# A change to a kernel

A Trainium2 kernel in Tile. Each change is traced through the code before it is run; then its result is given, and at the end why.

## The inputs

From the reference program:

~~~python
D_MODEL = 1024
BATCH = 1
SEQ = 512
DEPTH = 1
DN_HEADS = 4
DN_HEAD_DIM = 128
DN_WIDTH = DN_HEADS * DN_HEAD_DIM
CONV_WIDTH = 4
CHUNK = 64
SWA_HEADS = 8
SWA_KV_HEADS = 2
SWA_GROUP = SWA_HEADS // SWA_KV_HEADS
SWA_HEAD_DIM = 64
SWA_WIDTH = SWA_HEADS * SWA_HEAD_DIM
SWA_KV_WIDTH = SWA_KV_HEADS * SWA_HEAD_DIM
WINDOW = 128
MIX_WIDTH = DN_WIDTH + SWA_WIDTH
IN_SIZES = (3 * DN_WIDTH, DN_WIDTH, DN_HEADS, DN_HEADS, SWA_WIDTH, SWA_KV_WIDTH, SWA_KV_WIDTH)
IN_COLS = sum(IN_SIZES)
N_EXPERTS = 32
TOP_K = 4
D_FF = D_MODEL
SWIGLU_ALPHA = 1.702
SWIGLU_LIMIT = 7.0
MOE_BLOCK = 128
EPS = 1e-6
NEG = -1e30
kernel_name = 'hybrid_deltanet_swa_moe_adaln'
_drawn_inputs = setup_inputs
def setup_inputs(seed: int = 0) -> dict:
    key = jax.random.key(seed)
    ks = jax.random.split(key, 24)
    L = DEPTH
    def nrm(k, shape, scale):
        return jax.random.normal(k, shape, jnp.float32) * scale
    dt = jnp.exp(jax.random.uniform(ks[8], (L, DN_HEADS), jnp.float32,
                                    math.log(1e-3), math.log(1e-1)))
    return {
        'x': nrm(ks[0], (BATCH, SEQ, D_MODEL), 1.0),
        'c': nrm(ks[1], (BATCH, D_MODEL), 1.0),
        'w_ada': nrm(ks[2], (L, D_MODEL, 6 * D_MODEL), 0.5 * D_MODEL ** -0.5),
        'b_ada': nrm(ks[3], (L, 6 * D_MODEL), 0.02),
        'norm1_w': 1.0 + nrm(ks[4], (L, D_MODEL), 0.02),
        'w_in': nrm(ks[5], (L, D_MODEL, IN_COLS), D_MODEL ** -0.5),
        'conv_w': nrm(ks[6], (L, CONV_WIDTH, 3 * DN_WIDTH), CONV_WIDTH ** -0.5),
        'a_log': jnp.log(jax.random.uniform(ks[7], (L, DN_HEADS), jnp.float32, 1.0, 16.0)),
        'dt_bias': dt + jnp.log(-jnp.expm1(-dt)),
        'dn_norm_w': 1.0 + nrm(ks[9], (L, DN_HEAD_DIM), 0.02),
        'q_norm_w': 1.0 + nrm(ks[10], (L, SWA_HEAD_DIM), 0.02),
        'k_norm_w': 1.0 + nrm(ks[11], (L, SWA_HEAD_DIM), 0.02),
        'sinks': nrm(ks[12], (L, SWA_HEADS), 1.0),
        'w_out': nrm(ks[13], (L, MIX_WIDTH, D_MODEL), MIX_WIDTH ** -0.5),
        'norm2_w': 1.0 + nrm(ks[14], (L, D_MODEL), 0.02),
        'w_router': nrm(ks[15], (L, D_MODEL, N_EXPERTS), D_MODEL ** -0.5),
        'b_router': nrm(ks[16], (L, N_EXPERTS), 0.01),
        'w_up': nrm(ks[17], (L, N_EXPERTS, D_MODEL, 2 * D_FF), D_MODEL ** -0.5),
        'b_up': nrm(ks[18], (L, N_EXPERTS, 2 * D_FF), 0.01),
        'w_down': nrm(ks[19], (L, N_EXPERTS, D_FF, D_MODEL), D_FF ** -0.5),
        'b_down': nrm(ks[20], (L, N_EXPERTS, D_MODEL), 0.01),
    }
def setup_inputs(seed=0):
    import zlib
    import numpy as np
    out = dict(_drawn_inputs(seed))
    spreads = {}
    factors = {'norm1_w': 5.3,
     'dn_norm_w': 6.733,
     'q_norm_w': 8.0,
     'k_norm_w': 8.0,
     'sinks': 44.136,
     'norm2_w': 11.554,
     'b_router': 21.733,
     'b_up': 48.695,
     'b_down': 177.061}
    for name, (base, spread) in spreads.items():
        noise = np.random.default_rng([zlib.crc32(name.encode()), seed]).standard_normal(out[name].shape)
        drawn = base * np.exp(spread * noise) if base else spread * noise
        out[name] = jnp.asarray(drawn.astype(out[name].dtype))
    for name, factor in factors.items():
        out[name] = (out[name] * factor).astype(out[name].dtype)
    return out
~~~

## The kernel

This version passes the check below. Parts that the changes do not touch are left out, as marked.

~~~python
from collections import defaultdict
from contextlib import ExitStack
import numpy as np
import concourse.bass as bass
import concourse.tile as tile
from concourse import mybir
from concourse._compat import with_exitstack
F32 = mybir.dt.float32
F32R = mybir.dt.float32r
I32 = mybir.dt.int32
U32 = mybir.dt.uint32
AF = mybir.ActivationFunctionType
OP = mybir.AluOpType
AX = mybir.AxisListType
PSUM = bass.MemoryType.PSUM
DRAM = bass.MemoryType.DRAM
P = 128
D = 1024
T = 512
NT = T // P
KT = D // P
NE = 32
TOPK = 4
EPS = 1e-6
BIG = 1e33
RING = 3
RING2 = 9
RING3 = 3
RINGE = 1
OVQ = 17
THEN, THEN1 = 2, 6
RINGS = {"w": RING2, "r": RING, "v": RING3 - 1, "vy": 1, "e": RINGE}
SLACK = 0.1
CONV_END = "V"
PR = {"swa": 1, "conv": 5, "cend": 4, "in": 4, "late": 1, "z": 2, "load": 1, "yS": 7, "fin": 3, "rt": 4, "yT": 3, "rec": 1, "oout": 2}
UBANKS = 6
SLOT = 2048
ROWS = 640
CAP = 640
OVER = 128
SW = 256
NSTAT = 1
NB = [4] + [7, 5, 5, 4, 4, 4] + [3] * 9 + [2] * 14 + [1] * 2
NBMAX = max(NB)
SEQ = [4, 2, 3, 2, 4, 2, 2, 2, 3, 3, 3, 2, 4, 5, 2, 4, 3, 2, 2, 3, 2, 7, 2, 3, 3, 2, 5, 2, 2, 1, 3, 1]
ORDER = []
for _n in SEQ:
    ORDER.append(next(_r for _r in range(NE) if NB[_r] == _n and _r not in ORDER))
def _bonus(e):
    return np.where(e < NSTAT, 100000 * (NSTAT - e), 0)
LASTING = ("ID", "I64", "IOTA", "JADD64", "CAPR", "PIDX")
def _constants():
# ... lines 53 to 70 left out
    parts += [
# ... lines 72 to 81 left out
        ("KCOL", (NE - 1 - p % NE + _bonus(p % NE))[:, None]),
        ("CAPR", np.broadcast_to((32 * np.asarray(NB))[None, :], (P, NE))),
        ("RELM", np.where((rel >= 0) & (rel < 128), rel, BIG)),
    ]
# ... lines 86 to 93 left out
CST, COFF = _constants()
NLAST = sum(COFF[_n][1] for _n in LASTING)
def _ap(t, offset, dims):
    return bass.AP(tensor=t.tensor, offset=t.offset + offset, ap=[list(d) for d in dims])
class Flow:
    LAT = {"P": 0.12, "V": 0.2, "S": 0.2, "G": 0.2, "D": 2.5, "N": 0.0}
    def __init__(self, depth):
        self.depth, self.taken, self.back = depth, defaultdict(int), defaultdict(list)
        self.free, self.done, self.tasks, self.now = defaultdict(float), {}, [], 0.0
    def mark(self, *key):
        self.done[key] = self.now
    def give(self, *tags):
        for t in tags:
            self.back[t].append(self.now)
    def add(self, prio, gen):
        t = [prio, len(self.tasks), self.now, None, gen]
        self.tasks.append(t)
        self.step(t)
    def step(self, t):
        t[3] = next(t[4], None)
        while t[3] is not None and not isinstance(t[3][0], str):
            if not all(k in self.done for k in t[3]):
                return
            t[2] = max([t[2]] + [self.done[k] for k in t[3]])
            t[3] = next(t[4], None)
    def start(self, t):
        at = max(t[2], self.free[t[3][0][0]])
        for tag in t[3][2:]:
            n = self.taken[tag] - self.depth[tag]
            if n >= len(self.back[tag]):
                return None
            if n >= 0:
                at = max(at, sorted(self.back[tag])[n])
        return at
# ... lines 128 to 155 left out
def layer_kernel(ctx: ExitStack, tc: tile.TileContext, A, out, probe=None):
    nc = tc.nc
    V, S, G, TE = nc.vector, nc.scalar, nc.gpsimd, nc.tensor
    def see(name, ap):
        if probe is not None:
            probe(name, ap)
    def bc(ap, shape):
        return ap.to_broadcast(shape)
    const = ctx.enter_context(tc.tile_pool(name="const", bufs=1))
    ring = ctx.enter_context(tc.tile_pool(name="ring", reuse_waits="tile", bufs=RING))
    dram = ctx.enter_context(tc.tile_pool(name="dram", bufs=1, space=DRAM))
    def slot(name):
        return ring.tile([P, SLOT], F32, name=name, tag="r")
    mix = ExitStack()
    early = ExitStack()
    ce = early.enter_context(tc.tile_pool(name="ce", bufs=1, reuse_waits="tile"))
    me = early.enter_context(tc.tile_pool(name="me", reuse_waits="tile", bufs=2))
    first = ExitStack()
    ma = first.enter_context(tc.tile_pool(name="ma", reuse_waits="tile", bufs=3))
    mo = mix.enter_context(tc.tile_pool(name="mo", reuse_waits="tile", bufs=2, side="right"))
    mf = mix.enter_context(tc.tile_pool(name="mf", reuse_waits="tile", bufs=2, side="right"))
    mh = mix.enter_context(tc.tile_pool(name="mh", reuse_waits="tile", bufs=2, side="right"))
    mz = mix.enter_context(tc.tile_pool(name="mz", reuse_waits="tile", bufs=2, side="right"))
    ppD = mix.enter_context(tc.tile_pool(name="ppD", bufs=3, space=PSUM))
    ppO = mix.enter_context(tc.tile_pool(name="ppO", bufs=1, space=PSUM))
    ppS = mix.enter_context(tc.tile_pool(name="ppS", bufs=2, space=PSUM))
    ppA = mix.enter_context(tc.tile_pool(name="ppA", bufs=2, space=PSUM))
    def bank(tag, name):
        return {"a": ppA, "d": ppD, "s": ppS, "o": ppO}[tag].tile([P, 512], F32, name=name, tag=tag)
    def pool_of(tag):
        return {"z": mz, "h": mh, "oS": mo, "kv": mo}.get(tag, mf if tag in ("x", "cv", "sv", "hh") else me)
    def big(tag, name, bufs):
        return pool_of(tag).tile([P, 2048], F32, name=name, tag=tag, bufs=bufs)
    def wk(tag, name, bufs, n=T):
        return pool_of(tag).tile([P, n], F32, name=name, tag=tag, bufs=bufs)
# ... lines 191 to 193 left out
    cst = const.tile([P, NLAST], F32, name="cst")
    cse = ce.tile([P, CST.shape[1] - NLAST], F32, name="cse")
    def C(name, a=0, b=None):
        o, w = COFF[name]
        t, o = (cst, o) if o < NLAST else (cse, o - NLAST)
        return t[:, o + a:o + (w if b is None else b)]
# ... lines 200 to 216 left out
    small = ce.tile([P, 48], F32, name="small")
    for n, a, w in (("a_log", 0, 4), ("dt_bias", 4, 4), ("sinks", 8, 8), ("b_router", 16, 32)):
        G.dma_start(small[:, a:a + w], _ap(A[n], 0, [[0, P], [1, w]]))
    bada = me.tile([24, 256], F32, name="bada", bufs=1)
    G.dma_start(bada, b_ada.rearrange("o (r n) -> (o r) n", n=256))
    eps_t = ce.tile([P, 4], F32, name="eps_t")
# ... lines 223 to 225 left out
    TAGS = {"cv": 4, "hu": 3, "act": 3, "aT": 4}
    one = const.tile([P, 1], F32, name="one")
    V.memset(one, 1.0)
    def rsqrt(out_, in_, bias, scale):
        S.activation(out_, in_, AF.Ln, bias=bias, scale=scale)
        S.activation(out_, out_, AF.Exp, scale=-0.5)
    def rsqrt_exact(out_, in_, eps, scale, tmp):
        V.tensor_scalar(in_, in_, scale, eps, op0=OP.mult, op1=OP.add)
        S.activation(out_, in_, AF.Ln)
        S.activation(out_, out_, AF.Exp, scale=-0.5)
        V.tensor_tensor(tmp, out_, out_, op=OP.mult)
        V.scalar_tensor_tensor(tmp, tmp, -0.5, in_, op0=OP.mult, op1=OP.mult)
        V.scalar_tensor_tensor(out_, tmp, 1.5, out_, op0=OP.add, op1=OP.mult)
    cols = ce.tile([P, 83], F32, name="cols")
    def columns(t, a, n):
        ps = bank("d", "ps_rows")
        TE.transpose(ps[:, 0:n], t, ident[:n, :n])
        V.tensor_copy(cols[:, a:a + n], ps[:, 0:n])
    columns(rows0, 0, 8)
    state = {}
    def behind(late, early):
        tc.add_manual_dep(late.ins, early.ins.name,
                          mybir.DependencyInfo(mybir.DependencyClass.NoSync, mybir.DependencyReason.DATA), reason="order")
    def high(x_, hi):
        S.copy(hi.bitcast(F32R), x_)
    def low(x_, hi, lo, eng):
        eng.tensor_tensor(lo.bitcast(F32R), x_, hi, op=OP.subtract)
        return hi.bitcast(F32R), lo.bitcast(F32R)
    def split(x_, hi, lo, eng):
        high(x_, hi)
        return low(x_, hi, lo, eng)
    def mm3(acc, w, x_, start, stop):
        for q, (a, b) in enumerate(((0, 0), (0, 1), (1, 0))):
            TE.matmul(acc, lhsT=w[a], rhs=x_[b], start=start and q == 0, stop=stop and q == 2)
    cact = ce.tile([P, 8], F32, name="cact")
    def silu_c():
        S.activation(cact, cols[:, 0:8], AF.Exp, scale=-1.0)
        V.tensor_scalar(cact, cact, 1.0, None, op0=OP.add)
        V.reciprocal(cact, cact)
        V.tensor_tensor(cact, cact, cols[:, 0:8], op=OP.mult)
    rstd = ce.tile([P, 3, NT], F32, name="rstd")
    ss1 = ce.tile([P, 2, NT], F32, name="ss1")
# ... lines 268 to 286 left out
    sc1 = ce.tile([P, 2, 8], F32, name="sc1")
    a1 = ce.tile([P, 8], F32, name="a1")
# ... lines 289 to 292 left out
    def weigh(acc, w, k):
        if k:
            V.scalar_tensor_tensor(acc, w, cact[:, k:k + 1], acc, op0=OP.mult, op1=OP.add)
        else:
            V.tensor_scalar(acc, w, cact[:, 0:1], None, op0=OP.mult)
    zt = [big("z", "sw", 2) for _ in range(2)]
    swt = [t[:, :1536].rearrange("p (i n) -> p i n", n=768) for t in zt]
    av = ce.tile([P, NT, 8], F32, name="av")
# ... lines 301 to 304 left out
    def fetch(k):
        w = {0: lambda n: big("l1", n, 1), 4: slot}.get(k, lambda n: ma.tile([P, SLOT], F32, name=n, tag="a"))("wa")
        acc[k] = w = w.rearrange("p (k r n) -> p k r n", r=2, n=P)
        for r in range(2):
            nc.sync.dma_start(w[:, :, r], adv[:, :, D * r + P * k:D * r + P * k + P])
        if k % 2 == 0:
            raw[k // 2] = slot("wt")[:, :1552].rearrange("p (k n) -> p k n", n=776)
            nc.sync.dma_start(raw[k // 2], wiv[:, k:k + 2, 2048:2824])
            wl[k // 2] = (big("l", "wl", 3) if k < 6 else big("l1", "wl", 1))[:, :1552].rearrange("p (k n) -> p k n", n=776)
    def weigh_block(k, a, b):
        for q in range(a, b):
            weigh(acc[k][:, 0], acc[k][:, q], q)
    def sum_rows(k):
        for r in range(2):
            TE.matmul(pm[:, 2 * k + r:2 * k + r + 1], lhsT=acc[k][:, 0, r], rhs=one, start=True, stop=True)
    def modulate(k):
        V.tensor_tensor(sc1[:, :, k], pm[:, 2 * k:2 * k + 2], cols[:, 16:32].rearrange("p (r k) -> p r k", r=2)[:, :, k], op=OP.add)
        V.scalar_tensor_tensor(a1[:, k:k + 1], sc1[:, 1, k:k + 1], 1.0, cols[:, 8 + k:9 + k], op0=OP.add, op1=OP.mult)
        hm[k] = wk("cv", "hm", 4)
        S.activation(hm[k], hT[k], AF.Identity, bias=sc1[:, 0, k:k + 1], scale=a1[:, k:k + 1])
    def tok_mm(i, k):
        for acc_, n0, n1, j, n in ((tq[i], 8, 520, 0, 1), (tkv[i // 2][:, 256 * (i % 2):256 * (i % 2) + 256], 520, 776, i % 2, 2)):
            mm3(acc_, [h[:, P * i:P * i + P] for h in hx[k]], [w[:, n0:n1] for w in wtok[k]],
                k == 0 and j == 0, k == KT - 1 and j == n - 1)
    def win_half(t, lo, hf, eng):
        hs = slice(D * hf, D * hf + D)
        h, l = split(t[:, hs], wk("x", "wih", 4, D), lo[:, hs], eng)
        return [(h[:, 256 * k:256 * k + 256], l[:, 256 * k:256 * k + 256]) for k in range(4)]
# ... lines 333 to 340 left out
    with tc.manual_schedule(engines={nc.vector.engine, nc.scalar.engine, nc.tensor.engine}):
        for k in range(KT + 1):
# ... lines 343 to 352 left out
            if k < KT:
# ... lines 354 to 357 left out
                if k == 3:
                    w0 = ma.tile([P, SLOT], F32, name="wi", tag="a")
# ... lines 360 to 370 left out
    def tv(n):
        return 0.09 + 0.001 * n
    def ts(n):
        return 0.17 + 0.00073 * n
    def tg_(n):
        return 0.2 + 0.002 * n
    gb = ce.tile([P, NT, 2, 4], F32, name="gb")
    ea = ce.tile([P, 4], F32, name="ea")
    xa = ce.tile([P, NT, 4], F32, name="xa")
    mn = ce.tile([P, NT, 4], F32, name="mn")
    be = ce.tile([P, NT, 4], F32, name="be")
    gP = ce.tile([P, 2, 2, 8], F32, name="gP")
    egc = ce.tile([P, 2, 8], F32, name="egc")
    ekd = ce.tile([P, 2, 8], F32, name="ekd")
    dec = ce.tile([P, 2, 2, 8], F32, name="dec")
# ... lines 386 to 403 left out
        S.activation(mn, mn, AF.Ln, bias=one1)
# ... lines 405 to 407 left out
        V.scalar_tensor_tensor(xa, xa, 0.0, mn, op0=OP.max, op1=OP.add)
        V.scalar_tensor_tensor(gb[:, :, 0, :], xa, -1.0, bc(ea[:, None, :], [P, NT, 4]), op0=OP.mult, op1=OP.mult)
        V.tensor_scalar(be, be, 1.0, None, op0=OP.add)
# ... lines 411 to 439 left out
    def sigmoid(a, e):
        yield "S", ts(T)
        S.activation(e, a, AF.Abs)
        yield "S", ts(T)
        S.activation(e, e, AF.Exp, scale=-1.0)
        yield "S", ts(T)
        S.activation(e, e, AF.Ln, bias=one1)
        yield "V", tv(T)
        V.scalar_tensor_tensor(e, a, 0.0, e, op0=OP.min, op1=OP.subtract)
        yield "S", ts(T)
        S.activation(e, e, AF.Exp)
# ... lines 451 to 469 left out
    def project(c0, j):
        a = None
        for k in range(KT):
            yield [("win", c0, k // 4)]
            yield ("P", 0.66) + (("a",) if k == 0 else ())
            if a is None:
                a = bank("a", "ps_ch")
            mm3(a, [w[:, P * j:P * j + P] for w in wins[c0, k // 4][k]], hx[k], k == 0, k == KT - 1)
        return a
    def conv_end(a, ct, dst, key):
        def tap(i):
            return cols[:, 32 + 12 * i + ct:33 + 12 * i + ct]
        yield "S", ts(T), "cv"
        y = wk("cv", "cv", 4)
        S.activation(y, a, AF.Copy, scale=tap(3))
# ... lines 485 to 508 left out
    def gate_end(a, h):
        yield "N", 0.0, "cv"
        e = wk("cv", "sg", 4)
        yield from sigmoid(a, e)
        yield "V", tv(T)
        V.scalar_tensor_tensor(state["zT"][:, h, :], a, cols[:, 80:81], e, op0=OP.mult, op1=OP.mult)
        flow.give("a", "cv")
        flow.mark("z", h)
    def gate(p, prio):
        yield [("values", 2, 1)]
        if p == 0:
            state["zT"] = big("z", "zT", 2).rearrange("p (h t) -> p h t", t=T)
        for j in range(2):
            a = yield from project(1536 + 256 * p, j)
            flow.add(prio, gate_end(a, 2 * p + j))
        flow.give("x", "x", "r")
        flow.mark("zmm", p)
    modd = dram.tile([4, D], F32, name="modd")
    g2s = const.tile([P, 256], F32, name="g2s")
    lw = {}
    def late_loads():
        spare = [t[:, D * q:D * q + D] for t in (oSt, state["LL"]) for q in range(2)]
        for r in range(2, 6):
            for k in range(KT):
                yield "D&", 1.5, "lp"
                n = (KT * r + k) % 6
                lw[r, k] = spare[n] if n < 4 else lp.tile([P, D], F32, name="wl", tag="a", bufs=2)
                nc.sync.dma_start(lw[r, k], adv[:, k, D * r:D * r + D])
                flow.mark("lw", r, k)
# ... lines 538 to 565 left out
    kS = const.tile([P, T], F32, name="kS")
    ssq = ce.tile([P, NT, 10], F32, name="ssq")
    rq = ce.tile([P, NT, 10], F32, name="rq")
    rt = ce.tile([P, NT, 10], F32, name="rt")
    qS, po = {}, {}
    def newton(out_, in_, eps, scale, tmp):
        yield "V", 0.15
        V.tensor_scalar(in_, in_, scale, eps, op0=OP.mult, op1=OP.add)
        yield "S", 0.45
        S.activation(out_, in_, AF.Ln)
        S.activation(out_, out_, AF.Exp, scale=-0.5)
        yield "V", 0.45
        V.tensor_tensor(tmp, out_, out_, op=OP.mult)
        V.scalar_tensor_tensor(tmp, tmp, -0.5, in_, op0=OP.mult, op1=OP.mult)
        V.scalar_tensor_tensor(out_, tmp, 1.5, out_, op0=OP.add, op1=OP.mult)
# ... lines 581 to 593 left out
    def swa_heads(i):
# ... lines 595 to 614 left out
        qS[i] = lp.tile([P, 4, P], F32, name="qS", bufs=2)
# ... lines 616 to 621 left out
    def swa_weights(i, kv):
# ... lines 623 to 626 left out
        L = state["LL"][:, 1024 * kv:1024 * kv + 1024].rearrange("p (h k) -> p h k", k=256)
# ... lines 628 to 643 left out
        mx, nm, den, es = (me.tile([P, 4], F32, name=f"sm{q}") for q in range(4))
# ... lines 645 to 656 left out
        V.tensor_tensor(den, den, es, op=OP.add)
# ... lines 658 to 664 left out
    def swa_values(i, kv):
        yield [("weights", i, kv)] + ([("values", i, 0)] if kv else [])
        L = state["LL"][:, 1024 * kv:1024 * kv + 1024].rearrange("p (h k) -> p h k", k=256)
        kts = range(0 if i else 1, 2)
        for kt in kts:
# ... lines 670 to 691 left out
    def flat(t):
        return t.rearrange("p n c -> p (n c)")
    def col3(t, n, m):
        return bc(t[:, :, None], [P, n, m])
    def mat(name):
        return ml.tile([P, 8, 64], F32, name=name, tag="m", bufs=7)
    def pairs(dst, lhs, rhs):
        for n in range(8):
            for hp in range(2):
                o = slice(64 * hp, 64 * hp + 64)
                TE.matmul(dst[o, 64 * n:64 * n + 64], lhsT=lhs[o, n, :], rhs=rhs(o, n), start=True, stop=True)
    U64, ST64, I64 = (bc(C(n)[:, None, :], [P, 8, 64]) for n in ("U64", "ST64", "I64"))
    LV = [bc(C(f"LV{i}")[:, None, :], [P, 8, 64]) for i in range(6)]
    Vt, Kg, Kd, aq, Am, XTs = {}, {}, {}, {}, {}, {}
    nrm = ce.tile([P, 6, 2, 8], F32, name="nrm")
    M = 8 * 64
# ... lines 708 to 738 left out
        V.tensor_scalar(rqp, rqp, EPS, float(P), op0=OP.add, op1=OP.mult)
        flow.give("d")
        flow.mark("rq", p)
    def decay(p):
# ... lines 743 to 750 left out
        TE.matmul(pD, lhsT=C("USTR"), rhs=flat(Gm), start=True, stop=True)
        flow.give("m")
        yield "S", ts(M), "m"
        E = mat("E")
# ... lines 755 to 763 left out
        aq[p] = ml.tile([P, 8, 64], F32, name=f"aq{p}", bufs=1)
# ... lines 765 to 826 left out
    def levels(p):
        for i in range(1, 6):
            if i > 2:
                yield [("Y", p, i - 2)]
            yield [("A", p)]
            yield "G", tg_(M), "m"
            BT = state["BT", p, i] = mat("BT")
            G.tensor_tensor(BT, Am[p], LV[i], op=OP.mult)
            flow.mark("BT", p, i)
        flow.give("m")
    def flipped(X, name):
        yield "P", 1.0, "d"
        pt = bank("d", "ps_XT")
        pairs(pt, X, lambda o, n: ident[o, o])
        yield "S", ts(M), "m"
        XT = mat(name)
        S.copy(flat(XT), pt)
        flow.give("d")
        return XT
    def again(p, i, X):
        state["XT"] = yield from flipped(X, "XT")
        flow.mark("XT", p, i)
    def inverse(p):
        yield [("A", p)]
        yield "V", tv(M), "m"
        XT = mat("XT")
        V.tensor_tensor(XT, Am[p], LV[0], op=OP.mult)
        yield "V", tv(M)
        V.tensor_tensor(XT, XT, I64, op=OP.add)
# ... lines 856 to 859 left out
        X = mat("X")
        S.copy(flat(X), pX)
        flow.give("d")
        for i in range(1, 6):
# ... lines 864 to 866 left out
            BT = state["BT", p, i]
# ... lines 868 to 871 left out
            Y = mat("Y")
# ... lines 873 to 885 left out
            if i < 5:
# ... lines 887 to 890 left out
                X = X2
            flow.give("m", "m")
            XT = XT2
# ... lines 894 to 927 left out
    g2p = const.tile([P, 512], F32, name="g2p")
    h2d = dram.tile([ROWS, D], F32, name="h2d")
    ted = dram.tile([2 * NE * CAP, 1], F32, name="ted")
    sums = const.tile([P, 2, NT, NE], F32, name="sums")
    gsa, ohs = sums[:, 0], sums[:, 1]
    oha = kS.rearrange("p (i k e) -> p i k e", k=TOPK, e=NE)
    slots = const.tile([P, NT, 3, TOPK], F32, name="slots")
    ten = const.tile([P, SW], F32, name="ten")
    def modulation(*names):
        gm = big("hh", "gm", 2)
        for q, n in enumerate(names):
            r = ("g1", "s2", "a2", "g2").index(n)
            yield [("late", r + 2)]
            bcv[n] = gm[:, D * q:D * q + D]
            yield "D&", 1.5
            nc.sync.dma_start(bcv[n], bc(modd[r:r + 1], [P, D]))
            flow.mark(n)
# ... lines 945 to 1016 left out
    def out_delta(i):
        yield [("wod",), ("yS", i), ("oT", 2 * i + 1)]
        for hf in range(2):
            a = None
            for j in range(4):
                yield ("P", 0.86) + (("a",) if j == 0 else ())
                if a is None:
                    a = bank("a", "ps_y")
                TE.matmul(a, lhsT=state["oT"][:, j, P * i:P * i + P], rhs=wo[4 + j][:, 512 * hf:512 * hf + 512],
                          start=(j == 0), stop=(j == 3))
            flow.add(PR["rt"] - 1, out_end(i, hf, a))
    def out_end(i, hf, a):
        yield "V", tv(T), "cv"
        tmp = wk("cv", "yt", 4)
        V.tensor_tensor(tmp, a, bcv["g1"][:, 512 * hf:512 * hf + 512], op=OP.mult)
        flow.give("a")
        yield "V", tv(T)
        yv = y1[i][hf]
        V.tensor_tensor(yv, yv, tmp, op=OP.add)
        flow.give("cv")
        flow.mark("y", i, hf)
# ... lines 1038 to 1053 left out
    def router_bias():
        yield [("wr",), ("s2",)]
        s2c = ce.tile([P, KT], F32, name="s2c")
        state["sb"] = sb = ce.tile([P, NE], F32, name="sb")
# ... lines 1058 to 1093 left out
    def rooms():
        yield [("oT", 7)]
        if "room" not in state:
            state["room"] = True
            t = big("z", "room", 2)
            spare.extend([[t[:, 512 * q:512 * q + 512] for q in (0, 1)], [t[:, 512 * q:512 * q + 512] for q in (2, 3)]])
        yield "N", 0.0, "room"
        return spare.pop(0)
    def leave(room):
        spare.append(room)
        flow.give("room")
    def route(i):
# ... lines 1106 to 1153 left out
        ix = ce.tile([P, 8], U32, name="ix", bufs=2)
        si4 = ce.tile([P, TOPK], I32, name="si4", bufs=2)
# ... lines 1156 to 1168 left out
        TE.matmul(pos, lhsT=C("LT"), rhs=ohs[:, i], start=(i == 0), stop=True)
# ... lines 1170 to 1193 left out
    def finish(i):
# ... lines 1195 to 1206 left out
        yield "S", 0.3
        S.copy(gT, pg[:3 * NE, 0:P])
        flow.give("s")
        for hf in range(2):
# ... lines 1211 to 1225 left out
    def recur():
        yield [("in", 0), ("in", 1)] + [("late", r) for r in range(2, 6)] + [("values", 3, 1)]
        once.close()
        state["ml2"] = ml2 = early.enter_context(tc.tile_pool(name="ml2", bufs=2, reuse_waits="tile"))
        state["oT"] = big("z", "oT", 2).rearrange("p (h t) -> p h t", t=T)
        Sst = None
        for n in range(8):
            vn = ml2.tile([P, 2, P], F32, name="vn", bufs=3)
# ... lines 1234 to 1251 left out
            if n < 7:
                Snew = ml2.tile([P, 4, P], F32, name="Sst")
# ... lines 1254 to 1271 left out
    def output(n, vn, Sst):
# ... lines 1273 to 1287 left out
        on = ml2.tile([P, 2, P], F32, name="on")
        yield "S", ts(256)
        S.copy(on, pA[:, 0:256].rearrange("p (q e) -> p q e", e=P))
        if n:
            for p in range(2):
# ... lines 1293 to 1295 left out
        ssd = ml2.tile([P, 2], F32, name="ssd")
        osq = ml2.tile([P, 2, P], F32, name="osq")
# ... lines 1298 to 1306 left out
        S.activation(ssd, ssd, AF.Exp, scale=-0.5)
# ... lines 1308 to 1319 left out
        flow.mark("oT", n)
    ex = ce.tile([P, 3, NE], F32, name="ex")
    kr, perm = (ex[:, q] for q in (0, 1))
    cnt, er = (const.tile([P, NE], F32, name=n) for n in ("cnt", "er"))
    ec = const.tile([P, 8], F32, name="ec")
    eri = const.tile([NE, NE], I32, name="eri")
    ngr = (32 * NBMAX + P - 1) // P
    gi = const.tile([P, ngr, NE], I32, name="gi")
    pieces = ((64, NBMAX // 2), (32, (NBMAX + 1) // 2))
    si = {w: const.tile([P, n, NE], I32, name=f"si{w}") for w, n in pieces}
    sg = {w: const.tile([P, n, NE], F32, name=f"sg{w}") for w, n in pieces}
    permc = ex[:, 1:3].rearrange("p c e -> p (c e)")
    def ranks():
# ... lines 1333 to 1352 left out
        yield "P", 0.3, "d"
        pe = bank("d", "ps_er")
        TE.matmul(pe[:NE, 0:NE], lhsT=bc(C("PIDX")[:NE], [NE, NE]), rhs=perm[:NE], start=True, stop=True)
        TE.matmul(pe[:NE, NE:2 * NE], lhsT=bc(ec[:NE, 1:2], [NE, NE]), rhs=perm[:NE], start=True, stop=True)
        yield "S", 0.5
        S.copy(eri, pe[:NE, 0:NE])
        S.copy(er[:NE], pe[:NE, 0:NE])
        S.copy(cnt[:NE], pe[:NE, NE:2 * NE])
        flow.give("d")
    def places():
        yield [("perm",)] + [("ten", i) for i in range(NT)]
        yield "P", 0.5, "d"
        pgi = bank("d", "ps_gi")
        for g in range(ngr):
            TE.matmul(pgi[:, NE * g:NE * g + NE], lhsT=ten[:, P * g:P * g + P], rhs=perm, start=True, stop=True)
        yield "V", 0.2
        V.tensor_scalar(gi.rearrange("p g e -> p (g e)"), pgi[:, :NE * ngr], C("ROWT"), None, op0=OP.add)
        flow.give("d")
        for w, n in pieces:
            yield "P", 0.9, "d"
            pv = bank("d", "ps_sl")[:, :2 * n * NE].rearrange("p (b c e) -> p b c e", c=2, e=NE)
            for b in range(n):
                for j in range(P // w):
                    TE.matmul(pv[w * j:w * j + w, b].rearrange("p c e -> p (c e)"), lhsT=ten[:, 64 * b:64 * b + w], rhs=permc,
                              start=True, stop=True)
            yield "S", 0.2
            S.copy(sg[w], pv[:, :, 1])
            yield "V", 0.6
            for b in range(n):
                V.tensor_scalar(si[w][:, b], pv[:, b, 0], float(P // w), C("JROW%d" % w, b % 2, b % 2 + 1), op0=OP.mult, op1=OP.add)
            flow.give("d")
    first.close()
    ml = early.enter_context(tc.tile_pool(name="ml", bufs=2, reuse_waits="tile"))
    once = ExitStack()
    lp = once.enter_context(tc.tile_pool(name="lp", reuse_waits="tile", bufs=1))
    n2q = lp.tile([P, 256], F32, name="n2q")
    G.dma_start(n2q, _ap(A["norm2_w"], 0, [[256, 4], [0, 32], [1, 256]]))
    state["LL"] = big("l1", "LL", 1)
    with tc.manual_schedule(engines={nc.vector.engine, nc.scalar.engine, nc.tensor.engine, nc.gpsimd.engine, nc.sync.engine}):
        columns(rows2, 32, 51)
        for i in range(NT):
            (V.tensor_copy if i % 2 else S.copy)(swt[i // 2][:, i % 2, 0:512], tq[i])
        for i in range(2):
            (V.tensor_copy if i % 2 else S.copy)(swt[i][:, :, 512:768], tkv[i].rearrange("p (i n) -> p i n", n=256))
        def chain(*tasks):
            for t in tasks:
                yield from t
        def swa():
            flow.add(PR["swa"], swa_norms())
            for i in range(NT):
                flow.add(PR["swa"], swa_heads(i))
                for kv in range(2):
                    flow.add(PR["swa"], swa_weights(i, kv))
                    flow.add(PR["swa"] - 1, swa_values(i, kv))
            yield [("norms",)]
# ... lines 1408 to 1416 left out
        for p in range(2):
            for f in (lengths, decay, turned, inverse, levels):
                flow.add(PR["in"] + (f is levels), f(p))
        flow.add(PR["swa"], swa())
        flow.add(1, late_loads())
# ... lines 1422 to 1436 left out
    ringe = ctx.enter_context(tc.tile_pool(name="ringe", bufs=RINGE, reuse_waits="tile"))
    ring2 = ctx.enter_context(tc.tile_pool(name="ring2", bufs=RING2, reuse_waits="tile"))
    w_up, b_up, w_down = A["w_up"], A["b_up"], A["w_down"]
    state.update(chunk=0)
    def units(n):
        return [(64 * q, 64) for q in range(n // 2)] + [(32 * (n - 1), 32)] * (n % 2)
    def widths(n):
        return sorted({w for _, w in units(n)}, reverse=True)
    rings = [(ring2, "w")] * RING2 + [(ring, "r")] * RING + [(None, "v")] * RING3 + [(ringe, "e")] * RINGE
    def wslot():
        pool, tag = rings[state["chunk"] % len(rings)]
        state["chunk"] += 1
        return pool.tile([P, SLOT], F32, name="we", tag=tag, bufs=RINGS[tag])
    def load_bias(e, n, b):
        bu = b_up[0, e:e + 1] if isinstance(e, int) else b_up[0, bass.ds(e, 1)]
        for w in widths(n):
            bv = bu.rearrange("o (h j n) -> (o j) h n", h=2, j=P // w)
            bt = b[w].rearrange("(j q r) (h n) -> j q r h n", q=w // 32, r=32, h=2)
            for q in range(w // 32):
                nc.sync.dma_start(bt[:, q, 0], bv)
    def weights_of(e):
        if isinstance(e, int):
            return w_up[0, e], w_down[0, e]
        return tuple(w[0, bass.ds(e, 1)].rearrange("o r n -> (o r) n") for w in (w_up, w_down))
    def load_up(up, then=None, at=0):
        wu = []
        for k in range(KT):
            if k == at and then is not None:
                then()
            t = wslot()
            nc.sync.dma_start(t, up[P * k:P * k + P])
            wu.append(t.rearrange("p (h n) -> p h n", h=2))
        return wu
    def load_down(dn):
        wd = []
        for kt in range(0, KT, 2):
            t = wslot().rearrange("p (f n) -> p f n", n=D)
            nc.sync.dma_start(t, dn[P * kt:P * kt + 256].rearrange("(f p) n -> p f n", p=P))
            wd += [t[:, 0], t[:, 1]]
        return wd
    ahead = weights_of(ORDER[0])
    ahead = (load_up(ahead[0]), load_down(ahead[1]))
# ... lines 1479 to 1484 left out
    def room_for(name, bufs=1):
        return ctx.enter_context(tc.tile_pool(name=name, bufs=bufs, side="right", reuse_waits="tile"))
    ringo, hup, actp, moe, aTp, ringy, moel, misc = (room_for(n) for n in ("ringo", "hu", "act", "moe", "aT", "ringy", "moel", "misc"))
    rings[RING2 + RING:-RINGE] = [(ringo, "v")] * (RING3 - 1) + [(ringy, "vy")]
    bias = [{w: misc.tile([P, 16 * w], F32, name=f"bias{w}{q}") for w in (32, 64)} for q in range(2)]
# ... lines 1490 to 1492 left out
    pU = ctx.enter_context(tc.tile_pool(name="pU", bufs=UBANKS, space=PSUM, reuse_waits="tile"))
    pT_ = ctx.enter_context(tc.tile_pool(name="pT", bufs=2, space=PSUM, reuse_waits="tile"))
    def gather(n, gidx):
        xs = []
        for g in range((n + 3) // 4):
            rows_ = 32 * min(4, n - 4 * g)
            xg = moe.tile([P, D], F32, name="xg", bufs=3)
            xs.append((xg, rows_))
            state["gather"] = G.indirect_dma_start(
                out=xg[:rows_], out_offset=None, in_=h2d, in_offset=bass.IndirectOffsetOnAxis(ap=gidx(g)[:rows_], axis=0))
        return xs
    def turn(xs):
        xT = []
        for xg, rows_ in xs:
            xt_ = moe.tile([P, KT, P], F32, name="xTe", bufs=3)
            for hf in range(2):
                pt = pT_.tile([P, 512], F32, name="ps_xTe", tag="t").rearrange("p (k t) -> p k t", t=P)
                for k in range(4):
                    TE.transpose(pt[:, k, :rows_], xg[:rows_, 512 * hf + P * k:512 * hf + P * k + P], ident[:rows_, :rows_])
                state["turned", hf] = (S.copy if hf else V.tensor_copy)(xt_[:, 4 * hf:4 * hf + 4, :rows_], pt[:, :, :rows_])
            xT.append(xt_)
        return xT
    def spread_bias(n, b):
        bbs = {}
        for w in widths(n):
            bbs[w] = misc.tile([P, 2, 8 * w], F32, name=f"bb{w}", bufs=1)
            V.stream_shuffle(bbs[w].rearrange("p h n -> p (h n)"), b[w], [0] * 32)
        return bbs
    def passes(n):
        out_, banks = [[]], 0
        for u in units(n):
            if banks + u[1] // 32 > UBANKS - 1:
                out_.append([])
                banks = 0
            out_[-1].append(u)
            banks += u[1] // 32
        return out_
    def turns(us, z):
        return us if z % 2 == 0 else us[::-1]
    def up_pass(us, wu, xT, at):
        pu = {u: [pU.tile([P, 512], F32, name="ps_up", tag="u") for _ in range(u[1] // 32)] for u in us}
        for k in range(KT):
            for f in at.pop(k, ()):
                f()
            for u in turns(us, k):
                s0, w = u
                m = 8 * w
                lhsT = xT[s0 // P][:, k, s0 % P:s0 % P + w]
                for q, t in enumerate(pu[u]):
                    for j in range(P // w):
                        rhs = wu[k][:, q, m * j:m * j + m] if w == 64 else wu[k][:, :, m * j:m * j + m]
                        TE.matmul(t[w * j:w * j + w], lhsT=lhsT, rhs=rhs, start=(k == 0), stop=(k == KT - 1))
        return pu
    def swiglu(u, pu, bbs):
        w = u[1]
        m = 8 * w
        pg, pl = pu if w == 64 else (pu[0][:, 0:m], pu[0][:, m:2 * m])
        g, sgm = (hup.tile([P, 512], F32, name="hu", bufs=TAGS["hu"])[:, 0:m] for _ in range(2))
        l = actp.tile([P, 512], F32, name="act", bufs=TAGS["act"])[:, 0:m]
        V.tensor_tensor(g, pg, bbs[w][:, 0], op=OP.add)
        V.tensor_scalar(g, g, 7.0, None, op0=OP.min)
        S.activation(sgm, g, AF.Sigmoid, scale=1.702)
        V.tensor_tensor(l, pl, bbs[w][:, 1], op=OP.add)
        V.tensor_scalar(l, l, 7.0, -7.0, op0=OP.min, op1=OP.max)
        V.tensor_tensor(g, g, sgm, op=OP.mult)
        V.scalar_tensor_tensor(l, l, 1.0, g, op0=OP.add, op1=OP.mult)
        return l
    def turn_act(u, l):
        m = 8 * u[1]
        pt = pT_.tile([P, 512], F32, name="ps_aT", tag="t")
        for a in range(0, m, P):
            TE.transpose(pt[:, a:a + P], l[:, a:a + P], ident)
        t = aTp.tile([P, 512], F32, name="aT", bufs=TAGS["aT"])
        S.copy(t[:, 0:m], pt[:, 0:m])
        return t.rearrange("p (f t) -> p f t", t=P)
    def down(us, wd, aT):
        py = {u: pU.tile([P, 512], F32, name="ps_dn", tag="u") for u in us}
        for kt in range(KT):
            for u in turns(us, kt):
                w = u[1]
                m, nf = 8 * w, w // 16
                for j in range(P // w):
                    TE.matmul(py[u][w * j:w * j + w, 0:m], lhsT=aT[u][:, kt % nf, w * (kt // nf):w * (kt // nf) + w],
                              rhs=wd[kt][:, m * j:m * j + m], start=(kt == 0), stop=(kt == KT - 1))
        return py
    def put(u, py, sidx, gate):
        m = 8 * u[1]
        yv = moel.tile([P, 512], F32, name="yv", bufs=3)[:, 0:m]
        V.scalar_tensor_tensor(yv, py[:, 0:m], gate, gate2[u[1]], op0=OP.mult, op1=OP.mult)
        G.indirect_dma_start(out=outv[u[1]], out_offset=bass.IndirectOffsetOnAxis(ap=sidx, axis=0),
                             in_=yv, in_offset=None, compute_op=OP.add)
    lstd = dram.tile([NE, 3], I32, name="lstd")
    ntot = const.tile([1, 1], I32, name="ntot")
    tedv = ted.rearrange("(e s) c -> e (s c)", s=CAP)
    def overflow_list():
        te2 = sums.rearrange("p c i e -> p (c i e)")
        for i in range(NT):
            pt = pT_.tile([P, 512], F32, name="ps_te", tag="t")
            pay = hup.tile([P, 512], F32, name="pay", tag="hu", bufs=TAGS["hu"])
            table(i, SW, pay[:, 0:256], [lambda: hup.tile([P, 512], F32, name="sel", tag="hu", bufs=TAGS["hu"])] * 2, pt[:, 0:SW])
# ... lines 1593 to 1597 left out
        pt = pT_.tile([P, 512], F32, name="ps_te2", tag="t")
        for q, t in enumerate((ten, te2)):
            TE.matmul(pt[:64, SW * q:SW * q + SW], lhsT=C("I64"), rhs=t[:, 0:SW], start=True, stop=True)
        te3 = aTp.tile([P, 512], F32, name="te3", tag="aT", bufs=TAGS["aT"])
# ... lines 1602 to 1606 left out
        te4 = aTp.tile([P, 512], F32, name="te4", tag="aT", bufs=TAGS["aT"])
# ... lines 1608 to 1610 left out
        yield
        ta = hup.tile([P, 512], F32, name="ov", tag="hu", bufs=TAGS["hu"])
        tv = ta[:NE].rearrange("p (q e) -> p q e", e=NE)
        ov, nov, cumi, oh_, cm, tri = (tv[:, q] for q in range(8, 14))
        w = ec[:NE]
        V.tensor_tensor(ov, cnt[:NE], C("CAPR")[:NE], op=OP.subtract)
        V.memset(nov, 0.0)
        for m in range((T - 32 + OVER - 1) // OVER):
            V.scalar_tensor_tensor(nov, ov, float(OVER * m), nov, op0=OP.is_gt, op1=OP.add)
        pn = pT_.tile([P, 512], F32, name="ps_nov", tag="t")
        TE.transpose(pn[:NE, 0:NE], nov, ident[:NE, :NE])
        V.tensor_copy(cm, pn[:NE, 0:NE])
        V.tensor_scalar(tri, C("IOTA")[:NE, 0:NE], C("PIDX")[:NE], None, op0=OP.is_ge)
        TE.matmul(pn[:NE, NE:2 * NE], lhsT=cm, rhs=tri, start=True, stop=True)
        V.tensor_copy(cumi, pn[:NE, NE:2 * NE])
        V.tensor_scalar(oh_, cumi, C("PIDX")[:NE], None, op0=OP.is_le)
        V.tensor_reduce(w[:, 3:4], oh_, axis=AX.X, op=OP.add)
        V.tensor_tensor(oh_, oh_, cumi, op=OP.mult)
        V.tensor_reduce(w[:, 4:5], oh_, axis=AX.X, op=OP.max)
        V.tensor_tensor(w[:, 4:5], C("PIDX")[:NE], w[:, 4:5], op=OP.subtract)
        V.tensor_scalar(oh_, C("IOTA")[:NE, 0:NE], w[:, 3:4], None, op0=OP.is_equal)
        V.tensor_tensor(nov, oh_, er[:NE], op=OP.mult)
        V.tensor_reduce(w[:, 5:6], nov, axis=AX.X, op=OP.add)
        V.tensor_tensor(nov, oh_, C("CAPR")[:NE], op=OP.mult)
        V.tensor_reduce(w[:, 6:7], nov, axis=AX.X, op=OP.add)
        V.scalar_tensor_tensor(w[:, 6:7], w[:, 4:5], float(OVER), w[:, 6:7], op0=OP.mult, op1=OP.add)
        V.scalar_tensor_tensor(w[:, 6:7], w[:, 5:6], float(CAP), w[:, 6:7], op0=OP.mult, op1=OP.add)
        V.tensor_scalar(w[:, 7:8], w[:, 6:7], float(NE * CAP), None, op0=OP.add)
        lst = const.tile([NE, 3], I32, name="lst")
        V.tensor_copy(lst, w[:, 5:8])
        V.tensor_copy(ntot, cumi[0:1, NE - 1:NE])
        G.dma_start(lstd, lst)
    down_of = {0: ahead[1]}
    second = const.tile([1, 1], I32, name="second")
    def fetch_up(q):
        r = ORDER[q]
        e = nc.sync.value_load(second if q == 1 else eri[0:1, r:r + 1], min_val=0, max_val=NE - 1)
        def then():
            for p in range(q) if q == 1 else ():
                load_bias(ORDER[p], NB[ORDER[p]], bias[p % 2])
            load_bias(e, NB[r], bias[q % 2])
        ws = weights_of(e)
        wu = load_up(ws[0], then, THEN if q > 1 else THEN1)
        if q > 1:
            down_of[q - 1] = load_down(state["dn"])
        state["dn"] = ws[1]
        return wu
    def rows_of(q):
        r = ORDER[q]
        return gather(NB[r], lambda g: gi[:, g, r:r + 1])
    overflow = overflow_list()
    with tc.manual_schedule(engines={nc.sync.engine, nc.tensor.engine, nc.vector.engine, nc.scalar.engine}):
        xs = {0: rows_of(0)}
        behind(G.tensor_copy(second, eri[0:1, ORDER[1]:ORDER[1] + 1]), state["gather"])
        ups = {0: ahead[0], 1: fetch_up(1)}
        xs[1] = rows_of(1)
        xT = {0: turn(xs.pop(0))}
        for d in stores[-2:]:
            behind(d, state["turned", 1])
        bbs = {0: spread_bias(NB[ORDER[0]], bias[0])}
        acts, pend = {}, []
        for q in range(NE + 1):
            if q < NE:
                r = ORDER[q]
                def turn_acts():
                    for p, u, l in pend:
                        acts.setdefault(p, {})[u] = turn_act(u, l)
                    pend.clear()
                def turn_next():
                    if q + 1 < NE:
                        xT[q + 1] = turn(xs.pop(q + 1))
                    if q + 2 < NE:
                        xs[q + 2] = rows_of(q + 2)
                if 1 < q + 1 < NE:
                    ups[q + 1] = fetch_up(q + 1)
                elif q + 1 == NE:
                    down_of[q] = load_down(state["dn"])
                for z, us in enumerate(passes(NB[r])):
                    pu = up_pass(us, ups[q], xT[q], {2: [turn_acts], 5: [turn_next] if z == 0 else []})
                    for u in us:
                        pend.append((q, u, swiglu(u, pu[u], bbs[q])))
                xT.pop(q), ups.pop(q), bbs.pop(q)
                if q >= OVQ:
                    next(overflow, None)
            else:
                turn_acts()
            if q:
                r = ORDER[q - 1]
                us = units(NB[r])
                py = down(us, down_of.pop(q - 1), acts.pop(q - 1))
                for u in us:
                    put(u, py[u], si[u[1]][:, u[0] // 64, r:r + 1], sg[u[1]][:, u[0] // 64, r:r + 1])
            if q + 1 < NE:
                bbs[q + 1] = spread_bias(NB[ORDER[q + 1]], bias[(q + 1) % 2])
    total = nc.values_load(ntot, min_val=0, max_val=NE - 1)
    with tc.For_i(0, total, 1) as it:
        l1 = misc.tile([1, 3], I32, name="l1", bufs=1)
        nc.sync.dma_start(l1, lstd[bass.ds(it, 1)])
        e = nc.sync.value_load(l1[0:1, 0:1], min_val=0, max_val=NE - 1)
        rows2 = [nc.sync.value_load(l1[0:1, 1 + q:2 + q], min_val=q * NE * CAP, max_val=(q + 1) * NE * CAP - OVER) for q in range(2)]
        tk, tg = (ted[bass.ds(v, OVER)] for v in rows2)
        ts = misc.tile([P, 1], F32, name="ts", bufs=1)
        nc.sync.dma_start(ts[:OVER], tk)
        gx = misc.tile([P, 1], I32, name="gx", bufs=1)
        V.tensor_copy(gx[:OVER], ts[:OVER])
        sl = misc.tile([P, 2, 2], F32, name="sl", bufs=1)
        for j in range(2):
            for q, t in enumerate((tk, tg)):
                nc.sync.dma_start(sl[64 * j:64 * j + 64, q, :, None], t.rearrange("(b t) c -> t b c", t=64))
        sx = misc.tile([P, 2], I32, name="sx", bufs=1)
        V.tensor_scalar(sx, sl[:, 0], 2.0, C("JADD64"), op0=OP.mult, op1=OP.add)
        load_bias(e, OVER // 32, bias[0])
        wu, wd = weights_of(e)
        wu, wd = load_up(wu), load_down(wd)
        bo, xo, us = spread_bias(OVER // 32, bias[0]), turn(gather(OVER // 32, lambda g: gx)), units(OVER // 32)
        pu = up_pass(us, wu, xo, {})
        py = down(us, wd, {u: turn_act(u, swiglu(u, pu[u], bo)) for u in us})
        for u in us:
            put(u, py[u], sx[:, u[0] // 64:u[0] // 64 + 1], sl[:, 1, u[0] // 64:u[0] // 64 + 1])
_INS = ["x", "c", "w_ada", "b_ada", "norm1_w", "w_in", "conv_w", "a_log", "dt_bias", "dn_norm_w", "q_norm_w", "k_norm_w",
        "sinks", "w_out", "norm2_w", "w_router", "b_router", "w_up", "b_up", "w_down", "b_down"]
def kernel(**inputs):
    import concourse.bacc as bacc
    from concourse.bass_utils import run_bass_kernel_spmd
    nc = bacc.Bacc("TRN2", target_bir_lowering=False, num_devices=1)
    arrays = {f"in_{n}_dram": np.ascontiguousarray(inputs[n]) for n in _INS}
    arrays["in_cst_dram"] = CST
    aps = {n: nc.dram_tensor(f"in_{n}_dram", arrays[f"in_{n}_dram"].shape, mybir.dt.from_np(arrays[f"in_{n}_dram"].dtype),
                             kind="ExternalInput").ap() for n in _INS + ["cst"]}
    out = nc.dram_tensor("out_0_dram", (ROWS, D), F32, kind="ExternalOutput").ap()
    with tile.TileContext(nc) as tc:
        layer_kernel(tc, aps, out)
    r = run_bass_kernel_spmd(nc, [arrays], core_ids=[0])
    return r.results[0]["out_0_dram"][:T].reshape(1, T, D)
~~~

## The check

Each version is built for the chip and then run in the instruction-level simulator with its race detector on. The run must end, and the outputs must be finite and agree with the reference within bounds. A version can fail by a data race, a semaphore race, a deadlock, NaN or inf, wrong values, a read of memory that it has not written, or a refusal by the build. The simulator fills memory that was never written with NaN and refuses most reads of bytes that still belong to an earlier tile. Tile gives a tile its slot at its first write; tiles of one tag take their slots in the order in which the code first writes them, while other ready work may be reordered; a deadlock over slots is found when the kernel is built. The race detector takes semaphore waits and drains, with what follows from them, as order. Queue order serves between TensorE's matmuls and transposes, except in the row-tile case below; on another engine it does not order a compute instruction's write after an earlier compute instruction's read, whatever the distance. It also counts as data races, when nothing orders them, two engines on one PSUM bank and 32-partition quadrant, reads included; two matmuls from different row tiles of one tiling mode into one bank and quadrant; and two Pool instructions in which different Q7 cores both read or both write the same 16 partitions, the cores being counted from each operand's start partition. A wait on an engine's compute instruction covers its earlier compute instructions. Most reads of SBUF or PSUM bytes last written under another tensor's name are refused, padding included.

## Change 1, to the kernel above

~~~diff
--- before.py
+++ after.py
@@ -1,5 +1,5 @@
 from collections import defaultdict
-from contextlib import ExitStack
+from contextlib import ExitStack, nullcontext
 import numpy as np
 import concourse.bass as bass
 import concourse.tile as tile
@@ -1320,9 +1320,10 @@
         flow.mark("oT", n)
     ex = ce.tile([P, 3, NE], F32, name="ex")
     kr, perm = (ex[:, q] for q in (0, 1))
-    cnt, er = (const.tile([P, NE], F32, name=n) for n in ("cnt", "er"))
+    cnt = const.tile([P, NE], F32, name="cnt")
     ec = const.tile([P, 8], F32, name="ec")
     eri = const.tile([NE, NE], I32, name="eri")
+    cnti = const.tile([NE, NE], I32, name="cnti")
     ngr = (32 * NBMAX + P - 1) // P
     gi = const.tile([P, ngr, NE], I32, name="gi")
     pieces = ((64, NBMAX // 2), (32, (NBMAX + 1) // 2))
@@ -1356,7 +1357,7 @@
         TE.matmul(pe[:NE, NE:2 * NE], lhsT=bc(ec[:NE, 1:2], [NE, NE]), rhs=perm[:NE], start=True, stop=True)
         yield "S", 0.5
         S.copy(eri, pe[:NE, 0:NE])
-        S.copy(er[:NE], pe[:NE, 0:NE])
+        S.copy(cnti, pe[:NE, NE:2 * NE])
         S.copy(cnt[:NE], pe[:NE, NE:2 * NE])
         flow.give("d")
     def places():
@@ -1529,7 +1530,9 @@
         return out_
     def turns(us, z):
         return us if z % 2 == 0 else us[::-1]
-    def up_pass(us, wu, xT, at):
+    def held(u, count):
+        return nullcontext() if u[0] == 0 or count is None else tc.If(count > u[0])
+    def up_pass(us, wu, xT, at, count=None):
         pu = {u: [pU.tile([P, 512], F32, name="ps_up", tag="u") for _ in range(u[1] // 32)] for u in us}
         for k in range(KT):
             for f in at.pop(k, ()):
@@ -1538,10 +1541,11 @@
                 s0, w = u
                 m = 8 * w
                 lhsT = xT[s0 // P][:, k, s0 % P:s0 % P + w]
-                for q, t in enumerate(pu[u]):
-                    for j in range(P // w):
-                        rhs = wu[k][:, q, m * j:m * j + m] if w == 64 else wu[k][:, :, m * j:m * j + m]
-                        TE.matmul(t[w * j:w * j + w], lhsT=lhsT, rhs=rhs, start=(k == 0), stop=(k == KT - 1))
+                with held(u, count):
+                    for q, t in enumerate(pu[u]):
+                        for j in range(P // w):
+                            rhs = wu[k][:, q, m * j:m * j + m] if w == 64 else wu[k][:, :, m * j:m * j + m]
+                            TE.matmul(t[w * j:w * j + w], lhsT=lhsT, rhs=rhs, start=(k == 0), stop=(k == KT - 1))
         return pu
     def swiglu(u, pu, bbs):
         w = u[1]
@@ -1565,15 +1569,16 @@
         t = aTp.tile([P, 512], F32, name="aT", bufs=TAGS["aT"])
         S.copy(t[:, 0:m], pt[:, 0:m])
         return t.rearrange("p (f t) -> p f t", t=P)
-    def down(us, wd, aT):
+    def down(us, wd, aT, count=None):
         py = {u: pU.tile([P, 512], F32, name="ps_dn", tag="u") for u in us}
         for kt in range(KT):
             for u in turns(us, kt):
                 w = u[1]
                 m, nf = 8 * w, w // 16
-                for j in range(P // w):
-                    TE.matmul(py[u][w * j:w * j + w, 0:m], lhsT=aT[u][:, kt % nf, w * (kt // nf):w * (kt // nf) + w],
-                              rhs=wd[kt][:, m * j:m * j + m], start=(kt == 0), stop=(kt == KT - 1))
+                with held(u, count):
+                    for j in range(P // w):
+                        TE.matmul(py[u][w * j:w * j + w, 0:m], lhsT=aT[u][:, kt % nf, w * (kt // nf):w * (kt // nf) + w],
+                                  rhs=wd[kt][:, m * j:m * j + m], start=(kt == 0), stop=(kt == KT - 1))
         return py
     def put(u, py, sidx, gate):
         m = 8 * u[1]
@@ -1611,7 +1616,7 @@
         yield
         ta = hup.tile([P, 512], F32, name="ov", tag="hu", bufs=TAGS["hu"])
         tv = ta[:NE].rearrange("p (q e) -> p q e", e=NE)
-        ov, nov, cumi, oh_, cm, tri = (tv[:, q] for q in range(8, 14))
+        ov, nov, cumi, oh_, cm, tri, er = (tv[:, q] for q in range(8, 15))
         w = ec[:NE]
         V.tensor_tensor(ov, cnt[:NE], C("CAPR")[:NE], op=OP.subtract)
         V.memset(nov, 0.0)
@@ -1629,7 +1634,8 @@
         V.tensor_reduce(w[:, 4:5], oh_, axis=AX.X, op=OP.max)
         V.tensor_tensor(w[:, 4:5], C("PIDX")[:NE], w[:, 4:5], op=OP.subtract)
         V.tensor_scalar(oh_, C("IOTA")[:NE, 0:NE], w[:, 3:4], None, op0=OP.is_equal)
-        V.tensor_tensor(nov, oh_, er[:NE], op=OP.mult)
+        V.tensor_copy(er, eri)
+        V.tensor_tensor(nov, oh_, er, op=OP.mult)
         V.tensor_reduce(w[:, 5:6], nov, axis=AX.X, op=OP.add)
         V.tensor_tensor(nov, oh_, C("CAPR")[:NE], op=OP.mult)
         V.tensor_reduce(w[:, 6:7], nov, axis=AX.X, op=OP.add)
@@ -1668,10 +1674,11 @@
         for d in stores[-2:]:
             behind(d, state["turned", 1])
         bbs = {0: spread_bias(NB[ORDER[0]], bias[0])}
-        acts, pend = {}, []
+        acts, pend, counts = {}, [], {}
         for q in range(NE + 1):
             if q < NE:
                 r = ORDER[q]
+                counts[q] = TE.value_load(cnti[0:1, r:r + 1], min_val=0, max_val=T) if len(units(NB[r])) > 1 else None
                 def turn_acts():
                     for p, u, l in pend:
                         acts.setdefault(p, {})[u] = turn_act(u, l)
@@ -1686,7 +1693,7 @@
                 elif q + 1 == NE:
                     down_of[q] = load_down(state["dn"])
                 for z, us in enumerate(passes(NB[r])):
-                    pu = up_pass(us, ups[q], xT[q], {2: [turn_acts], 5: [turn_next] if z == 0 else []})
+                    pu = up_pass(us, ups[q], xT[q], {2: [turn_acts], 5: [turn_next] if z == 0 else []}, counts[q])
                     for u in us:
                         pend.append((q, u, swiglu(u, pu[u], bbs[q])))
                 xT.pop(q), ups.pop(q), bbs.pop(q)
@@ -1697,7 +1704,7 @@
             if q:
                 r = ORDER[q - 1]
                 us = units(NB[r])
-                py = down(us, down_of.pop(q - 1), acts.pop(q - 1))
+                py = down(us, down_of.pop(q - 1), acts.pop(q - 1), counts.pop(q - 1))
                 for u in us:
                     put(u, py[u], si[u[1]][:, u[0] // 64, r:r + 1], sg[u[1]][:, u[0] // 64, r:r + 1])
             if q + 1 < NE:
~~~

### Trace

1. The hunks, in order.
- Import: adds `nullcontext`.
- Tiles: `er` leaves `const`; `cnti` [32, 32] I32 joins `const`.
- `ranks`: the copy into `er` becomes `S.copy(cnti, pe[:NE, NE:2 * NE])`, read from PSUM tag "d".
- `held` and `up_pass`: the matmuls into the `ps_up` tiles (pool `pU`, tag "u", 6 banks) run under `tc.If(count > u[0])` when `u[0] != 0`.
- `down`: the same guard around the matmuls into `ps_dn` (tag "u").
- `overflow_list`: `er` becomes column block 14 of `ta` (tag "hu").
- `V.tensor_copy(er, eri)` precedes the multiply into `nov`.
- Main loop: `counts[q] = TE.value_load(cnti[0:1, r:r + 1], ...)` for ranks with more than one unit.
- `counts[q]` goes to `up_pass`, and `counts.pop(q - 1)` goes to `down`.

2. Space in `const`. `er` took 32 × 4 = 128 bytes per partition. `cnti` takes 128 bytes per partition. The total is unchanged.

3. `cnti`. `pe[:NE, NE:2 * NE]` is written by the second matmul into `pe`, before the copy. The first matmul's columns keep their data when the second starts with `start=True`, since only bits are cleared. ScalarE reads PSUM and writes a 4-byte dtype to SBUF, which is legal. Its neighbours `S.copy(eri, ...)` and `S.copy(cnt[:NE], ...)` run on the same engine, so no second engine enters the bank. `flow.give("d")` still follows all three. `cnti[0:1, r]` has r in 0..31 and is in range. `cnti[0, r]` is the token count of the expert at rank r, because `ec[:, 1]` is multiplied through `perm`; what `ec[:, 1]` holds is set in lines left out.

4. The moved `er`. `ta[:NE]` has 512 columns, so `tv` has 16 blocks of 32 and block 14 is columns 448..479, inside the tile. Who writes it before the read? `V.tensor_copy(er, eri)` does, on all 32 partitions, and Tile tracks the read by `V.tensor_tensor(nov, oh_, er, ...)` as a dependency. Both SBUF inputs start at partition 0. Values 0..31 convert exactly from I32. Whether left-out lines of `ranks` use `er` cannot be seen. This hunk closes.

5. Which units are guarded. `units(n)` gives `n // 2` units of width 64 and one of width 32 for odd n.
- q = 0: `SEQ[0] = 4`, rank 0, units (0,64), (64,64). Unit (64,64) is guarded by `count > 64`. `passes(4)`: 2 + 2 = 4 banks, within 5, one pass.
- q = 1: n = 2, one unit, `counts[1] = None`, no guard.
- q = 2: n = 3, rank 7, units (0,64), (64,32). Unit (64,32) is guarded by `count > 64`.
- q = 21: n = 7, rank 1, units (0,64), (64,64), (128,64), (192,32). Passes are [(0,64), (64,64)] and [(128,64), (192,32)]. The second pass is wholly guarded, by `count > 128` and `count > 192`.
- q = 31: n = 1, no guard.
Ranks with n of 3 or more: 0..15, sixteen ranks with at least one guarded unit.

6. Does a guard come out false? There are 512 × 4 = 2048 assignments over 32 experts, mean 64. Rank 0 is pinned by `_bonus` to expert 0, and the others are ordered by a key whose count term is left out; capacities falling with rank point to descending count. For every guard to hold: rank 1 above 192, ranks 2 and 3 above 128, ranks 0 and 4..15 above 64. That needs 193 + 258 + 13 × 65 = 1296 of 2048, which is arithmetically possible. It needs, however, about half the experts above the mean. The counts are likely skewed, as the fall of `NB` from 7 to 1 reflects. With a right skew the median, ranks 15 and 16, sits at or below the mean of 64. `NB` also gives rank 16 a capacity of 64, and rank 15's count lies next to it. At least one false guard is very likely, though it depends on the data.

7. A false guard in `up_pass`. Take unit (64,32) of a rank with count at most 64. All eight k trips skip `TE.matmul(t[w * j:w * j + w], ...)`, so its `ps_up` tile is never written. The caller is not guarded: `pend.append((q, u, swiglu(u, pu[u], bbs[q])))` runs for every u in `us`. In `swiglu`, `pg = pu[0][:, 0:m]` with m = 256, and `V.tensor_tensor(g, pg, bbs[w][:, 0], op=OP.add)` reads 128 partitions × 256 columns of that tile. Who last wrote those bytes? The tag "u" cycles over 6 banks: q = 0 takes four `ps_up` tiles, q = 1 two more, then `down` for q = 0 takes two `ps_dn` tiles in reused banks. From q = 2 on every bank of the tag holds an earlier `ps_up` or `ps_dn` tile. For q = 0 the banks were used earlier by the mixer's pools, which filled all 8 banks. The read therefore hits bytes last written under another tensor's name, which the simulator refuses. The suspicion does not close.

8. Would NaN come first? If a bank region had never been written, it would hold the NaN fill. The read in step 7 happens before any arithmetic result, and the banks are reused, so the refused read is met first.

9. `down`. The same unit skips its matmuls into `py[u]`, and `put` still runs `V.scalar_tensor_tensor(yv, py[:, 0:m], gate, ...)` unguarded. This is a second read of an unwritten tile, one trip later than step 7. A zero gate would hide finite stale data on the chip, but the read itself is refused.

10. Accumulation under true guards. `count` is constant over k, so a unit runs all eight trips or none. Each tile owns its bank, with `start=(k == 0)` per column tile in disjoint quadrants. No flags are mixed.

11. The build. Each `tc.If` is scheduled as a discrete unit, here inside `tc.manual_schedule`, with a condition loaded on TensorE only and the tile's first write inside the block at k = 0. The body holds only matmuls, so a TensorE register suits it. The number of blocks is large: guarded units are 1 + 3 + 2 + 2 + 3 + 9 = 20, each with 8 + 8 blocks, 320 in all. Sixteen `value_load` registers are added, about two live at once. Whether the builder accepts conditional blocks under a manual schedule, or a slot taken inside one, is not decided by the printed lines. A refusal or slot deadlock stays possible but unshown.

12. Weighing. The `er` and `cnti` hunks close. A build refusal would come earliest but rests on unknown builder behaviour. The fault that the printed lines show is the unguarded read in `swiglu` of a `ps_up` tile whose only writers are skipped, certain on every schedule once one count falls at or below its unit's start. The expected first failure is a read of PSUM that still holds another tile's data, with the read in `put` behind it.

Verdict before the run: it reads memory that it has not written, or goes out of bounds (chance of passing: 6 in 100).

### Result

The version read memory that it had not written, or went out of bounds.

~~~text
RuntimeError: Attempt to read data for psum tensor ps_up_4144 (id: 240) accessed memory that's potentially conflicting with
  - ps_bd_4017 (line 184, id: 234)
~~~

## Trying a fix

Step 7 found this: `ps_up_4144` is a skipped unit's bank, still holding mixer tile `ps_bd_4017` (line 184, `bank`), likely at q = 0. Step 9's `ps_dn` read is alike. Both tiles need an unconditional first write and a final one that readers can wait on, on TensorE.

~~~diff
--- before.py
+++ after.py
@@ -1542,5 +1542,5 @@
                 m = 8 * w
                 lhsT = xT[s0 // P][:, k, s0 % P:s0 % P + w]
-                with held(u, count):
+                with held(u, count if 0 < k < KT - 1 else None):
                     for q, t in enumerate(pu[u]):
                         for j in range(P // w):
@@ -1576,5 +1576,5 @@
                 w = u[1]
                 m, nf = 8 * w, w // 16
-                with held(u, count):
+                with held(u, count if 0 < kt < KT - 1 else None):
                     for j in range(P // w):
                         TE.matmul(py[u][w * j:w * j + w, 0:m], lhsT=aT[u][:, kt % nf, w * (kt // nf):w * (kt // nf) + w],
~~~

Trips 0 and 7 now always run, so each tile is overwritten by `start` and its group ends with `stop`; only trips 1 to 6 stay conditional, 240 blocks instead of 320. An empty unit gets a finite partial sum, which its gates, likely zero, cancel as they cancelled the full sum. No space is added. The main risk is a wait placed inside a skipped block that later TensorE work relies on, hidden until now. Chance of passing: 70 in 100.

The patched version passed the check.

The run confirms that the build takes the 240 conditional blocks and that the unwritten reads are gone; the patched version was not run on a chip. The patch cures the fault: `swiglu` and `put` now read tiles that TensorE has written. It gives up the skip of trips 0 and 7. That zero gates cancel the partial sum is a guess at left-out lines, which the pass supports. No run tried the patch without its `down` hunk, but the same rule asks for it, since `put` reads `py[u]` unguarded. The try says that both tiles need a final unconditional write as well; that is not shown, since no run kept trip 0 alone.

## Why change 1 failed

The check's rule decides: most reads of SBUF or PSUM bytes last written under another tensor's name are refused, and the one in `swiglu` is among them. Before the change, the `start=(k == 0)` matmuls ran unguarded for every unit, so each `ps_up` and `ps_dn` tile was written before its unguarded reader in `swiglu` or `put`.

On a chip the harm is unclear. The Trainium skill's page "PSUM — Partial Sum Buffer" says unwritten bytes keep old data, and whether that matters depends on gates and scatter rows set in left-out lines.

The trace in hindsight. The trace's verdict was right. Step 7 decided it: it named the unguarded read in `swiglu` and the mixer's pools as earlier owners at q = 0.

Step 6 rested on a guess about a skewed ranking and looked to ranks 15 and 16; the message points, likely, to rank 0, pinned by `_bonus`. Steps 3 and 4 rested partly on left-out lines of `ranks`. Step 9's "zero gate" was a guess. The run of the change settles step 11's doubt (the build accepted the blocks) and step 8's (the refusal came before NaN). Step 9's read in `put` was never reached in that run; the patch mends it as well.

To carry over. When a change puts the matmuls that fill a PSUM tile under a run-time condition, check that on the false branch either something still writes every byte that is read, as the `start=True` matmul does here, or the reads of the unwritten bytes are skipped too.
